# A change to a kernel

A Trainium2 kernel in Tile. Each change is traced through the code before it is run; then its result is given, and at the end why.

## The inputs

From the reference program:

~~~python
D_MODEL = 1024
BATCH = 1
SEQ = 1024
DEPTH = 1
HEAD_DIM = 64
N_HEADS = D_MODEL // HEAD_DIM
N_KV_HEADS = N_HEADS // 4
ATTN_WIDTH = N_HEADS * HEAD_DIM
KV_WIDTH = N_KV_HEADS * HEAD_DIM
WINDOW = 128
BLOCK = 128
ROT_DIM = HEAD_DIM // 4
ROPE_THETA = 500000.0
RNN_WIDTH = D_MODEL
RNN_BLOCK_WIDTH = 256
RNN_N_BLOCKS = RNN_WIDTH // RNN_BLOCK_WIDTH
LRU_C = 8.0
CONV_WIDTH = 4
NORM_EPS = 1e-6
SPLIT_SIZES = (ATTN_WIDTH, KV_WIDTH, KV_WIDTH, ATTN_WIDTH,
               RNN_WIDTH, RNN_WIDTH,
               D_MODEL, D_MODEL)
IN_WIDTH = sum(SPLIT_SIZES)
SPLIT_POINTS = tuple(int(v) for v in np.cumsum(SPLIT_SIZES)[:-1])
kernel_name = "hybrid_swa_sink_rglru_gated_block"
_drawn_inputs = setup_inputs
def setup_inputs(seed: int = 0) -> dict:
    key = jax.random.key(seed)
    ks = jax.random.split(key, 20)
    f32 = jnp.float32
    nrm = lambda k, shape, scale: jax.random.normal(k, shape, f32) * scale
    s = jax.nn.sigmoid(jnp.zeros(()))
    del s
    a_c = jax.random.uniform(ks[12], (DEPTH, RNN_WIDTH), f32, 0.9, 0.999)
    a_base = a_c ** (1.0 / LRU_C)
    lam = jnp.log(a_base) - jnp.log1p(-a_base)
    return {
        "x": nrm(ks[0], (BATCH, SEQ, D_MODEL), 1.0),
        "c": nrm(ks[1], (BATCH, D_MODEL), 1.0),
        "positions": jnp.broadcast_to(jnp.arange(SEQ, dtype=jnp.int32), (BATCH, SEQ)),
        "w_ada": nrm(ks[2], (DEPTH, D_MODEL, 3 * D_MODEL), 0.1 * D_MODEL ** -0.5),
        "b_ada": nrm(ks[3], (DEPTH, 3 * D_MODEL), 0.01),
        "norm_g": 1.0 + nrm(ks[4], (DEPTH, D_MODEL), 0.02),
        "w_in": nrm(ks[5], (DEPTH, D_MODEL, IN_WIDTH), D_MODEL ** -0.5),
        "attn_sinks": nrm(ks[6], (DEPTH, N_HEADS), 0.5),
        "conv_w": nrm(ks[7], (DEPTH, CONV_WIDTH, RNN_WIDTH), CONV_WIDTH ** -0.5),
        "conv_b": nrm(ks[8], (DEPTH, RNN_WIDTH), 0.01),
        "rg_wa": nrm(ks[9], (DEPTH, RNN_N_BLOCKS, RNN_BLOCK_WIDTH, RNN_BLOCK_WIDTH), RNN_BLOCK_WIDTH ** -0.5),
        "rg_ba": nrm(ks[10], (DEPTH, RNN_WIDTH), 0.01),
        "rg_wx": nrm(ks[11], (DEPTH, RNN_N_BLOCKS, RNN_BLOCK_WIDTH, RNN_BLOCK_WIDTH), RNN_BLOCK_WIDTH ** -0.5),
        "rg_bx": nrm(ks[13], (DEPTH, RNN_WIDTH), 0.01),
        "rg_lambda": lam,
        "w_attn_proj": nrm(ks[14], (DEPTH, ATTN_WIDTH, D_MODEL), ATTN_WIDTH ** -0.5),
        "w_rnn_proj": nrm(ks[15], (DEPTH, RNN_WIDTH, D_MODEL), RNN_WIDTH ** -0.5),
        "w_out": nrm(ks[16], (DEPTH, D_MODEL, D_MODEL), D_MODEL ** -0.5),
        "final_g": 1.0 + nrm(ks[17], (D_MODEL,), 0.02),
    }
def setup_inputs(seed=0):
    import zlib
    import numpy as np
    out = dict(_drawn_inputs(seed))
    spreads = {}
    factors = {'b_ada': 8.0,
     'norm_g': 8.0,
     'attn_sinks': 64.0,
     'conv_b': 200.0,
     'rg_wa': 64.0,
     'rg_ba': 64.0,
     'rg_wx': 5.856,
     'rg_bx': 200.0,
     'rg_lambda': 42.784,
     'w_attn_proj': 8.0,
     'final_g': 25.71}
    for name, (base, spread) in spreads.items():
        noise = np.random.default_rng([zlib.crc32(name.encode()), seed]).standard_normal(out[name].shape)
        drawn = base * np.exp(spread * noise) if base else spread * noise
        out[name] = __import__('jax').numpy.asarray(drawn.astype(out[name].dtype))
    for name, factor in factors.items():
        out[name] = (out[name] * factor).astype(out[name].dtype)
    return out
~~~

## The kernel

This version passes the check below. Parts that the changes do not touch are left out, as marked.

~~~python
import math
from contextlib import ExitStack, nullcontext
from itertools import chain
import numpy as np
import concourse.bass as bass
import concourse.tile as tile
from concourse import mybir
from concourse.masks import make_identity
from concourse._compat import with_exitstack
F32 = mybir.dt.float32
F32R = mybir.dt.float32r
U32 = mybir.dt.uint32
# ... lines 13 to 18 left out
P = 128
S = 1024
D = 1024
KC = 8
HALF = 512
NH = 16
NG = 4
# ... lines 26 to 28 left out
PK_C, PK_BSH, PK_BSC, PK_NG, PK_CW, PK_CB, PK_BA, PK_BX, PK_LAM = (
# ... lines 30 to 38 left out
SL = [slice(0, HALF), slice(HALF, S)]
@with_exitstack
def tile_hybrid_block(ctx, tc, x, pk, rows, posr, posi, invf, c_row, w_ss, w_gate, w_main, w_v,
                      w_g, w_ap, w_rp, w_out, out):
    nc = tc.nc
    V, A, G, T = nc.vector, nc.scalar, nc.gpsimd, nc.tensor
    def dma(dst, src, eng=nc.sync):
        dst, src = (a.bitcast(F32) if a.dtype == F32R else a for a in (dst, src))
        return eng.dma_start(dst, src)
# ... lines 48 to 51 left out
    def pool(st, name, bufs=1, **kw):
        return st.enter_context(tc.tile_pool(name=name, bufs=bufs, reuse_waits="tile", **kw))
    const = ctx.enter_context(tc.tile_pool(name="const", bufs=1))
    w_ctx = ExitStack()
    pad = w_ctx.enter_context(tc.tile_pool(name="pad", bufs=1, side="right"))
    pad.tile([P, PAD_R // 4], F32, name="pad_r")
    wp = w_ctx.enter_context(tc.tile_pool(name="wp", bufs=1, side="right"))
    pb_ctx = ExitStack()
    pb = pb_ctx.enter_context(tc.tile_pool(name="pb", bufs=1, space=PSUM, side="right"))
# ... lines 61 to 66 left out
    def pcol(base, i):
        return pk_t[:, base + i:base + i + 1]
# ... lines 69 to 75 left out
    def cast(dst, src, scale=1.0):
        if scale == 1.0:
            A.copy(dst[0][:], src)
        else:
            A.activation(dst[0][:], src, AF.Copy, scale=scale)
    def rest(dst, src, scale=1.0):
        if scale == 1.0:
            V.tensor_tensor(out=dst[1][:], in0=src, in1=f32(dst[0][:]), op=ALU.subtract)
        else:
            V.scalar_tensor_tensor(out=dst[1][:], in0=src, scalar=scale, in1=f32(dst[0][:]),
                                   op0=ALU.mult, op1=ALU.subtract)
    def split(dst, src, scale=1.0):
        cast(dst, src, scale)
        rest(dst, src, scale)
        return dst
    def load_w(src, scale=1.0):
        t = [load_half(src[:, SL[i]]) for i in range(2)]
        return [split(slot(), t[i], scale) for i in range(2)]
    cs_d = tc.dram_tile([24, S], F32, name="cs_d")
    cs4_d = tc.dram_tile([24, 4, S], F32, name="cs4_d")
    k_d = tc.dram_tile([512, S], F32, name="k_d")
    v_d = tc.dram_tile([P, 8, NG, 64], F32, name="v_d")
    vs_d = [tc.dram_tile([P, 8, P], F32, name=f"vs_d{g}") for g in range(NG)]
    dv_d = [tc.dram_tile([P, 8, P], F32, name=f"dv_d{g}") for g in range(NG)]
    gate_d = tc.dram_tile([1, D], F32, name="gate_d")
    q_d = [tc.dram_tile([512, S], F32, name=f"q_d{g}") for g in range(NG)]
    ga_d = [tc.dram_tile([2, P, S], F32, name=f"ga_d{g}") for g in range(NG)]
    sma_d = [tc.dram_tile([P, S], F32, name=f"sma_d{c}") for c in range(KC)]
    smr_d = [tc.dram_tile([P, S], F32, name=f"smr_d{c}") for c in range(KC)]
    yh_d = [tc.dram_tile([P, S], F32, name=f"yh_d{c}") for c in range(KC)]
    yl_d = [tc.dram_tile([P, S], F32, name=f"yl_d{c}") for c in range(KC)]
    sgr_d = [tc.dram_tile([P, S], F32, name=f"sgr_d{c}") for c in range(KC)]
# ... lines 108 to 117 stand in the diff
                a = hba.tile([P, HALF], F32R, name=f"{nm}a{kc}")
                b = b12.tile([P, HALF], F32R, name=f"{nm}b{kc}")
                lst.append([a[:], b[:]])
# ... lines 121 to 126 stand in the diff
          hx.tile([P, S], F32, tag="X", name="xT") for kc in range(KC)]
    def mm_k(ps, w, kc, terms="hl", xh=hh, xl=hl):
        h, l = w[kc // 4]
        c0 = (kc % 4) * P
        w_h, w_l = h[:, c0:c0 + P], l[:, c0:c0 + P]
        prods = [(w_h, xh), (w_l, xh)] if "h" in terms else []
        if "l" in terms:
            prods.append((w_h, xl))
        for ww, xx in prods:
            for hf in range(2):
                mm = T.matmul(ps[hf], ww, xx[kc][hf],
                              start=(kc == 0 and ww is w_h and xx is xh),
                              stop=(kc == KC - 1 and xx is xl))
        return mm
    def new_ps():
        t = psm.tile([P, 1024], F32, tag="main", name="pmain")
        return [t[:, SL[0]], t[:, SL[1]]]
    with ExitStack() as st:
        sp = st.enter_context(tc.tile_pool(name="start", bufs=1, side="right"))
# ... lines 146 to 156 left out
        for hf in range(2):
            T.matmul(bk[hf], one_row[:], c_row_t[:, SL[hf]], start=True, stop=True)
            A.copy(c_bc[:, SL[hf]], bk[hf])
# ... lines 160 to 167 left out
        def load_xt(i):
            t = sp.tile([P, D], F32, tag="xt", name="xt", bufs=10)
            dma(t[:], x[i * P:(i + 1) * P, :])
            xt.append(t)
# ... lines 172 to 176 left out
        def modulate(kc):
# ... lines 178 to 184 left out
            V.scalar_tensor_tensor(out=g1, in0=mods[:, 8 + kc:9 + kc],
                                   scalar=bsc1[:, kc:kc + 1], in1=pcol(PK_NG, kc),
                                   op0=ALU.add, op1=ALU.mult)
            V.tensor_tensor(out=shf, in0=shf, in1=pcol(PK_BSH, kc), op=ALU.add)
            return g1, shf
        def load_start(i):
            w = load_w(w_main[i], 0.125 if i == 2 else 1.0)
            starts.append((w, new_ps() if i < 2 else bk[2:]))
# ... lines 193 to 210 left out
        a1 = sub("a1", ang[:], t2[:])
        t1 = rnd("t1", a1[:], 2.0 ** 9)
        a0 = sub("a0", a1[:], t1[:])
# ... lines 214 to 217 left out
        def weighted(name, which):
            t = tiny(name)
            for i, (piece, unit) in enumerate(pieces):
# ... lines 221 to 255 left out
        for hf in range(2):
# ... lines 257 to 271 left out
            for kc in range(KC):
# ... lines 273 to 276 left out
                A.copy(xT[kc][:, SL[hf]], pt)
# ... lines 278 to 282 left out
        for a in range(3):
            dma(cs_d[a * 8:(a + 1) * 8, :].rearrange("f (b t) -> (f b) t", b=16),
                csn[:, a, :], G)
        dma(cs4_d, cs_d.unsqueeze(1).to_broadcast([24, 4, S]), G)
        for kc in range(KC):
# ... lines 288 to 296 left out
            for hf in range(2):
                last = A.copy(hh[kc][hf], xT[kc][:, SL[hf]])
            for hf in range(2):
                V.tensor_tensor(out=hl[kc][hf], in0=xT[kc][:, SL[hf]], in1=f32(hh[kc][hf]),
# ... lines 301 to 313 left out
    order.enter_context(tc.manual_schedule(engines={ET.PE, ET.Activation, ET.DVE, ET.Pool,
                                                    ET.SP}))
    hn = pool(h_ctx, "hn")
    nh = [hn.tile([P, S], F32R, name=f"nh{i}") for i in range(KC)]
    stp = pool(h_ctx, "stp")
    nl = [None] * KC
    B11 = [(hh[i][0], hl[i][0]) for i in range(4)]
    B21 = [(hh[i + 4][0], hl[i + 4][0]) for i in range(4)]
    B22 = [(hh[i + 4][1], hl[i + 4][1]) for i in range(4)]
    NT1, NT3, NT4, T2 = [], [], [], []
    def differences(i):
        b11, b12_ = xT[i][:, SL[0]], xT[i][:, SL[1]]
        b21, b22 = xT[i + 4][:, SL[0]], xT[i + 4][:, SL[1]]
        G.tensor_tensor(out=b11, in0=b11, in1=b12_, op=ALU.subtract)
        G.tensor_tensor(out=b12_, in0=b12_, in1=b22, op=ALU.subtract)
        G.tensor_tensor(out=b22, in0=b22, in1=b11, op=ALU.add)
        G.tensor_tensor(out=b21, in0=b21, in1=b22, op=ALU.subtract)
    def make_operands(i):
# ... lines 332 to 335 left out
        NT1.append((nh[i][:, SL[0]], nl[i][:, SL[0]]))
        NT3.append((nh[i][:, SL[1]], nl[i][:, SL[1]]))
        NT4.append((nh[i + 4][:, SL[0]], nl[i + 4][:, SL[0]]))
        T2.append((nh[i + 4][:, SL[1]], nl[i + 4][:, SL[1]]))
    W = {}
# ... lines 341 to 344 left out
    G.memset(ctab[64:128, :], 1.0)
    W["mgt"] = const.tile([P, P], U32, name="mgt")
    mf = rpp.tile([P, HALF], F32, tag="rh", name="mf", bufs=2)[:, :P]
    G.memset(mf, 1.0)
    G.affine_select(out=mf, in_=mf, pattern=[[1, P]], compare_op=ALU.is_gt, fill=0.0, base=0,
                    channel_multiplier=-1)
    G.tensor_copy(W["mgt"][:], mf)
    for b in range(2):
        dma(ctab[b * 32:(b + 1) * 32, :], cs4_d[0:8].rearrange("f j t -> (f j) t"), G)
    dma(stab[0:32, :], cs4_d[16:24].rearrange("f j t -> (f j) t"), G)
    dma(stab[32:64, :], cs4_d[8:16].rearrange("f j t -> (f j) t"), G)
    def blk(w=HALF):
        return stp.tile([P, HALF], F32, tag="c", name="c", bufs=5)[:, :w]
    def rope_a(src, th, dst):
        t = {}
        def f1():
# ... lines 361 to 363 left out
            V.tensor_tensor(out=t["ra"], in0=src(), in1=ctab[:, SL[th]], op=ALU.mult)
        def f2():
            sw = t["sw"][0:64, :]
            V.tensor_tensor(out=sw, in0=sw, in1=stab[:, SL[th]], op=ALU.mult)
            V.tensor_tensor(out=t["ra"][0:64, :], in0=t["ra"][0:64, :], in1=sw, op=ALU.add)
        return [("AD", 1.16, 0.69, f1), ("D", 0, 1.38, f2)] + rope_b(
            lambda: t["ra"], th, dst, 0)
    def rope_b(src, th, dst, r0=P):
# ... lines 372 to 375 left out
        def f2():
            t["l"] = rpp.tile([P, HALF], F32R, tag="rl", name="rlo", bufs=2)
            V.tensor_tensor(out=t["l"][:], in0=src(), in1=f32(t["h"][:]), op=ALU.subtract)
            dma(dst[r0:r0 + P, SL[th]], t["h"][:])
            dma(dst[r0 + 2 * P:r0 + 3 * P, SL[th]], t["l"][:])
        return [("A", 0.62, 0, f1), ("D", 0, 0.69, f2)]
    def now(*lists):
        for steps in zip(*lists):
            for st_ in steps:
                st_[3]()
    class Load:
        pe = act = dve = 0.0
    def put(st_):
        Load.act = max(Load.act, Load.pe) + st_[1]
        Load.dve = max(Load.dve, Load.pe) + st_[2]
        st_[3]()
    fixed = {}
    waiting = [], []
    def background(d):
        for n, todo in enumerate(waiting * 3):
            while todo and callable(todo[0]) and todo[0]():
                todo.pop(0)
            if not todo or callable(todo[0]):
                continue
            group, end = todo[0], Load.pe + d + (2.8 if n == 0 else 2.2 if n == 1 or "rush" in W else 0.0)
            a, v = (sum(st_[k] for st_ in group) for k in (1, 2))
            if (not a or max(Load.act, Load.pe) + a <= end) and (
                    not v or max(Load.dve, Load.pe) + v <= end):
                for st_ in todo.pop(0):
                    put(st_)
    def slots(d):
        t = []
        def f():
            t.append(W["slot"])
            return W["slot"] >= t[0] + d
        return f
    def at_slot(t, *steps):
        for i, st_ in enumerate(steps):
            for one in st_ if isinstance(st_, list) else [st_]:
                fixed.setdefault(t + i, []).append(one)
    SLOT, GATE = 2.75, 5.5
    def product(ps, w, b, first=True):
        h, l = w
        for kc in range(4):
            c = slice(kc * P, (kc + 1) * P)
            for i, (ww, xx_) in enumerate(((h, 0), (l, 0), (h, 1))):
# ... lines 422 to 424 left out
    class Pair:
        def __init__(self, c, sinks, scale=1.0):
            self.c, self.sinks, self.scale = c, sinks, scale
        def place(self, s, par, last):
            b1, b2, b3 = bk[0], bk[1 + par], bk[3]
            R, O, sc = {}, {}, self.scale
            self.ops, self.banks = O, (b1, b2, b3, bk[2 - par])
            def load(n):
                i, j = int(n[1]) - 1, int(n[2]) - 1
                return "S", 0, 0, lambda: R.__setitem__(
                    n, load_half(w_main[self.c + i][:, SL[j]]))
            def tsum(dst, a, b, op):
                def f():
                    R[dst] = wp.tile([P, HALF], F32, tag="ws", name="ws", bufs=3)[:]
                    V.tensor_tensor(out=R[dst], in0=R[a], in1=R[b], op=op)
# ... lines 440 to 445 left out
            def lo(n):
                return "D", 0, 0.69, lambda: rest(O[n], R[n], sc)
            SUB, ADD = ALU.subtract, ALU.add
            at_slot(s - 6, [load("A11"), load("A21")], load("A22"), load("A12"))
            at_slot(s - 2, [hi("A11"), tsum("S1", "A21", "A22", ADD)],
                    [hi("S1"), lo("A11"), tsum("S2", "S1", "A11", SUB)],
                    [lo("S1"), tsum("S3", "A21", "A11", SUB)],
                    hi("S2"),
                    [hi("A12"), lo("S2"), tsum("S4", "S2", "A12", SUB)],
                    [hi("S4"), lo("A12")], [hi("S3"), lo("S4")], lo("S3"))
            at_slot(s + (5 if last else 7), hi("A22"), lo("A22"))
# ... lines 457 to 462 left out
            at_slot(s + 1, ("A", 0.58, 0, lambda: A.copy(b1, b2)))
            at_slot(s + 2, keep("p5", b3))
            at_slot(s + 4, keep("u2", b2))
            at_slot(s + 5, *self.sinks["C11"](lambda: b1))
# ... lines 467 to 473 left out
            at_slot(s + 6, join(d12, "C12", lambda: T_["u2"][:], lambda: b3),
                    *k12(lambda: T_["C12"]))
            at_slot(s + 7, join(d22, "C22", lambda: b2, lambda: T_["p5"][:]),
                    *k22(lambda: T_["C22"]))
            if last:
                def add():
                    V.tensor_tensor(out=T_["u2"][:], in0=T_["u2"][:], in1=self.banks[3], op=ADD)
                at_slot(s + 7, keep("u2", b2), ("D", 0, 0.69, add),
                        *self.sinks["C21"](lambda: T_["u2"][:]))
            else:
                at_slot(s + self.sinks.get("late", 10), *self.sinks["C21"](lambda: b2))
# ... lines 485 to 489 left out
    behind = []
    def store(dst, src):
        if "att" in W:
            behind.append(lambda: dma(dst, src))
        else:
            dma(dst, src)
    def flush():
        while behind:
            behind.pop(0)()
    def tanh_sinks(dst, silu):
        def steps(j, th):
            def sink(s):
                t = {}
                def f1():
# ... lines 504 to 510 stand in the diff
                    store(dst[j][:, SL[th]], t["t"])
                return [("A", 0.62, 0, f1)] + ([("D", 0, 0.69, f2)] if silu else [])
            return sink
        return {"C11": steps(0, 0), "C12": (blk, steps(0, 1)), "C21": steps(1, 0),
                "C22": (blk, steps(1, 1))}
    def place(pairs):
        for i, p in enumerate(pairs):
            p.place(7 * i, i % 2, i == len(pairs) - 1)
    def run(pairs, extra):
        n = len(pairs)
        for t in range(-6, 7 * n + 14):
            i, k = divmod(t, 7)
            q = {0: (0, "A11", B11, 1, True), 1: (0, "S1", NT1, 2, True),
                 2: (-1, "A22", NT4, 1, False), 3: (0, "S2", T2, 1, False),
# ... lines 525 to 529 left out
            if 0 <= i + q[0] < n and t <= 7 * n:
                d = extra()
                p = pairs[i + q[0]]
# ... lines 533 to 535 left out
            for st_ in fixed.pop(t, ()):
                put(st_)
# ... lines 538 to 543 left out
    def open_rnn():
        rope_ctx.close()
        W["rn"] = pool(rn_ctx, "rnn")
    def xr_sinks(hb):
        xr = {}
        def row(ic):
            if "rn" not in W:
                open_rnn()
            if ic not in xr:
                xr[ic] = W["rn"].tile([P, S], F32, tag="xa", name="xr", bufs=2)
            return xr[ic]
        def copy(ic):
            return lambda s: [("A", 0.58, 0, lambda: A.copy(row(ic)[:, SL[0]], s()))]
        def half(ic):
            return lambda: row(ic)[:, SL[1]]
        def conv(ic):
            def add(s):
                c, t = 2 * hb + ic, {}
                x_ = xr[ic]
                def base():
                    t["xc"] = W["rn"].tile([P, S], F32, tag="xc", name="xc", bufs=2)
                    A.activation(t["xc"][:], x_[:], AF.Identity,
                                 scale=pcol(PK_CW + 24, c), bias=pcol(PK_CB, c))
                def tap(k):
                    o = t["xc"][:, 3 - k:]
                    V.scalar_tensor_tensor(out=o, in0=x_[:, :S - 3 + k],
                                           scalar=pcol(PK_CW + 8 * k, c), in1=o,
                                           op0=ALU.mult, op1=ALU.add)
                def hi():
                    t["h"] = W["rn"].tile([P, S], F32R, tag="xa", name="xch", bufs=2)
                    A.copy(t["h"][:], t["xc"][:])
                def lo():
                    t["l"] = W["rn"].tile([P, S], F32R, tag="xcl", name="xcl", bufs=2)
                    V.tensor_tensor(out=t["l"][:], in0=t["xc"][:], in1=f32(t["h"][:]),
# ... lines 578 to 584 stand in the diff
                waiting[1].extend([slots(1), [("A", 1.06, 0, hi)], slots(1),
                                   [("D", 0, 1.22, lo)]])
                if ic == 1:
                    waiting[1].extend(split0 + [lambda: start_gates(hb)])
            return add
        def c12(s):
            return []
        first = copy(0)
        other = copy(1)
        return {"C11": first, "C12": (half(0), lambda s: [("N", 0, 0, lambda: conv(0)(s))]),
                "C22": (half(1), lambda s: []),
                "C21": lambda s: other(s) + [("N", 0, 0, lambda: conv(1)(s))]}
    gq = []
    def gate_weights(hb, oc):
        t = {}
        def f0():
            t["r"] = load_half(w_g[2 * hb + oc])
        def f1():
            t["w"] = slot()
            cast(t["w"], t["r"])
        def f2():
            rest(t["w"], t["r"])
            W["gw", hb, oc] = t["w"]
            W["ready", hb, oc] = max(Load.act, Load.dve) + 0.4
        return [("S", 0, 0, f0)], [[("A", 0.62, 0, f1)], slots(1), [("D", 0, 0.69, f2)]]
    def ask(hb, oc):
        if ("g", (hb, oc)) not in W and (hb, oc) not in gq:
            gq.append((hb, oc))
        return ("g", (hb, oc)) in W
    def start_gates(hb):
# ... lines 615 to 629 stand in the diff
        if not gq or Load.pe < W.get(("ready", *gq[0]), 1e9):
            return 0.0
        hb, oc = gq.pop(0)
        wh, wl = W["gw", hb, oc]
        res = []
        for which in range(2):
            ps = psm.tile([P, 1024], F32, tag="main", name="pgate")
            for ic in range(2):
                h_, l_ = W["xc", hb, ic][:2]
                c0 = which * 256 + ic * P
                for i, (ww, xx_) in enumerate(((wh, h_), (wl, h_), (wh, l_))):
                    for hf in range(2):
                        W["pe"] = T.matmul(ps[:, SL[hf]], ww[:, c0:c0 + P], xx_[:, SL[hf]],
                                           start=(ic == 0 and i == 0),
                                           stop=(ic == 1 and i == 2))
            res.append(ps)
        W["g", (hb, oc)] = res
# ... lines 647 to 665 stand in the diff
            A.activation(tl("av"), t["rz"][:], AF.Exp, scale=-1.0)
        def a5():
            A.activation(t["rz"][:], t["av"][:], AF.Square)
        def d3():
            V.scalar_tensor_tensor(out=t["th"][:], in0=t["rz"][:], scalar=1.0, in1=t["th"][:],
                                   op0=ALU.add, op1=ALU.mult)
        def a6():
            A.activation(t["th"][:], t["th"][:], AF.Sqrt, scale=2.0 ** 20)
        def d4():
            V.scalar_tensor_tensor(out=t["it"][:], in0=t["th"][:], scalar=2.0 ** -10,
                                   in1=t["it"][:], op0=ALU.mult, op1=ALU.mult)
            dma(tl("gg", "th"), sgr_d[c])
        def d5():
            V.tensor_tensor_scan(out=t["rz"][:], data0=t["av"][:], data1=t["it"][:],
                                 initial=0.0, op0=ALU.mult, op1=ALU.add)
        def d6():
            V.tensor_tensor(out=t["rz"][:], in0=t["rz"][:], in1=t["gg"][:], op=ALU.mult)
        def a7():
            A.copy(tl("yh", "av", F32R), t["rz"][:])
            dma(yh_d[c], t["yh"][:], G if c == KC - 1 else nc.sync)
        def d7():
            V.tensor_tensor(out=tl("yl", "it", F32R), in0=t["rz"][:], in1=f32(t["yh"][:]),
                            op=ALU.subtract)
            dma(yl_d[c], t["yl"][:], G if c == KC - 1 else nc.sync)
        return [[[("A", 2.4, 0, a1)]], [[("A", 1.11, 0, a2), ("D", 0, 1.28, d1)]],
                [[("A", 2.35, 0, a3)], [("D", 0, 1.22, d2)]],
                [[("A", 1.06, 0, a4), ("A", 1.06, 0, a5)]], [[("D", 0, 1.22, d3)]],
                [[("A", 2.35, 0, a6)]], [[("D", 0, 1.22, d4)], [("D", 0, 2.29, d5)]],
                [[("D", 0, 1.22, d6)]], [[("A", 1.05, 0, a7)]], [[("D", 0, 1.22, d7)]]]
    def gate_row():
# ... lines 696 to 704 left out
        def step(c):
# ... lines 706 to 708 left out
            elif c == 0:
                V.tensor_scalar(out=t["acc"][:], in0=t[c][:], scalar1=pcol(PK_C, c),
                                scalar2=None, op0=ALU.mult)
            else:
                V.scalar_tensor_tensor(out=t["acc"][:], in0=t[c][:], scalar=pcol(PK_C, c),
                                       in1=t["acc"][:], op0=ALU.mult, op1=ALU.add)
        def last():
            psg = psm.tile([P, 1024], F32, tag="main", name="psg")
            for hf in range(2):
                T.matmul(psg[0:1, SL[hf]], pcol(PK_NG, 0), t["acc"][:, SL[hf]], start=True,
# ... lines 719 to 727 left out
        def spare(base):
            return pk_t[:, base:base + 8]
# ... lines 730 to 745 left out
        def lam_1():
# ... lines 747 to 751 left out
            V.memset(pcol(PK_NG, 0), 1.0)
        start()
        waiting[0].append(slots(5))
        todo = [[("A", 1.5, 0, lam_a)], [("D", 0, 1.0, lam_0)]]
        todo += [[("D", 0, 1.05, lambda j=j: [lam_j(j - i) for i in range(3)])]
                 for j in (8, 5, 2)]
        todo += [[("D", 0, 0.6, lam_1)]]
        for c in range(KC + 1):
            waiting[0].append([("D", 0, 1.28, lambda c=c: step(c))])
            if c + 2 <= KC:
                waiting[0].extend([slots(1), [("S", 0, 0, lambda c=c: load(c + 2))]])
            waiting[0].extend(todo[c:c + 1] or [slots(1)])
        waiting[0].extend([[("N", 0, 0, last)], slots(2), [("D", 0, 2.0, out_row)]])
    def v_prep(g):
# ... lines 766 to 775 left out
        def f2():
            for n_ in ("vs", "dv"):
                t[n_] = vpp.tile([P, 8, P], F32R, tag=n_, name=n_)
            A.copy(t["vs"][:, :, 0:64], t["v"][:])
            A.copy(t["dv"][:, :, 0:64], t["d"][:])
        def f3():
            for n_, d_, dst in (("v", "vs", vs_d), ("d", "dv", dv_d)):
                V.tensor_tensor(out=t[d_][:, :, 64:128], in0=t[n_][:],
                                in1=f32(t[d_][:, :, 0:64]), op=ALU.subtract)
                dma(dst[g], t[d_][:])
        waiting[1].extend([[("S", 0, 0, f0)], slots(4 if g else 7), [("D", 0, 0.85, f1)],
                           [("A", 1.24, 0, f2)], [("D", 0, 1.38, f3)]])
    at_ctx, psx_ctx = ExitStack(), ExitStack()
    at = psx = None
    U = {}
# ... lines 791 to 794 left out
        at = pool(at_ctx, "at", side="right")
# ... lines 796 to 798 left out
        load_kq(0)
        load_kq(1)
        load_v(0)
    def load_kq(m):
        g, t0 = m // 4, (m % 4) * 256
        ks = at.tile([P, 2, 384], F32R, tag="ks", name="ks", bufs=2)
        kv = k_d.rearrange("(b a r j) t -> j (a r) b t", b=2, a=2, r=32, j=4)[g]
        lo = P if t0 == 0 else 0
        for rep in range(2):
            dma(ks[rep * 64:(rep + 1) * 64, :, lo:], kv[:, :, t0 - P + lo:t0 + 256])
        qs = at.tile([P, 4, 256], F32R, tag="qs", name="qs", bufs=2)
        dma(qs[:], q_d[g].rearrange("(a j) t -> a j t", j=4)[:, :, t0:t0 + 256])
        U["kq", m] = ks, qs
    def load_v(m):
# ... lines 813 to 821 stand in the diff
        U["p", u] = px, at.tile([P, 2, 4], F32, tag="small", name="small", bufs=4)
        gs = slice(u // 8 * 4, u // 8 * 4 + 4)
        G.tensor_copy(px[:, :, P:P + 1], W["sink"][:, gs].unsqueeze(2))
    def scores(u):
        g, n = u // 8, u % 8
        ks, qs = U["kq", u // 2]
        qc = slice((n % 2) * P, (n % 2 + 1) * P)
        k0 = (n % 2) * P
        s_full = psx.tile([P, 1024], F32, tag="s", name="s_ps")
        s_ps = s_full[:].rearrange("p (j k) -> p j k", j=4)
        for j in range(4):
            o = s_ps[:, j, :] if n else s_ps[:, j, P:]
            for b in range(2):
                W["pe"] = T.matmul(o, qs[:, j, qc], ks[:, b, k0 + (0 if n else P):k0 + 256],
# ... lines 836 to 842 left out
    def maxima_d(u):
# ... lines 844 to 848 left out
        else:
            G.affine_select(out=p, in_=p, pattern=[[0, 4], [-1, P]], compare_op=ALU.is_ge,
                            fill=-1e30, base=0, channel_multiplier=1)
        V.tensor_reduce(out=sm[:, 0, :], in_=px[:], axis=AX.X, op=ALU.max, negate=True)
    def weights_a(u):
        s_ps, px, sm = U["s", u]
        for j in range(4):
            A.activation(px[:, j, :], px[:, j, :], AF.Exp, bias=sm[:, 0, j:j + 1],
# ... lines 857 to 869 left out
    def split_a(u):
        phc = at.tile([P, 4, P], F32R, tag="phc", name="phc")
        A.copy(phc[:], U["t", u][0][:])
        U["t", u].append(phc)
# ... lines 874 to 878 left out
    def masks(u):
        phc, plc = U["m", u]
        ms = []
        if u % 8:
            for s_, tag in ((phc, "phm"), (plc, "plm")):
                d_ = at.tile([P, 4, P], F32R, tag=tag, name=tag)
                G.affine_select(out=d_[:], in_=f32(s_[:]), pattern=[[0, 4], [1, P]],
                                compare_op=ALU.is_ge, fill=0.0, base=0,
                                channel_multiplier=-1)
                ms.append(d_)
        U["m", u] = [phc, plc], ms
    def values(u):
        n = u % 8
        vs, dv = U["v", u // 2]
        full, masked = U.pop(("m", u))
        prods = [((vs if n else dv)[:, n % 2, :], m) for m in full]
        prods += [(dv[:, n % 2, :], m) for m in masked]
        pv = psx.tile([P, 4 * P], F32, tag="v", name="pv")
        for i, (b, m) in enumerate(prods):
# ... lines 898 to 902 left out
    def join_a(u):
# ... lines 904 to 907 left out
        U["pv", u].append(ob)
# ... lines 909 to 917 left out
    yh, yl = [None] * KC, [None] * KC
    rp_acc, R, O = [], {}, {}
    def load_r(e):
        src = w_rp[e] if e < KC else w_ap[e - KC]
        R[e] = [load_half(src[:, SL[i]]) for i in range(2)]
    later_a, later_d = [], []
    def prep_r(e, i):
        def f1():
            O[e, i] = slot()
            cast(O[e, i], R[e][i])
        later_a.append(f1)
        later_d.append(lambda: rest(O[e, i], R[e][i]))
        if "att" not in W:
            do_later()
    def do_later():
        for todo in (later_a, later_d):
            while todo:
                todo.pop(0)()
    def load_y(c):
        if c < 2:
            hs, ls = [[t[2 * c + i][0] for i in range(2)] for t in (hh, hl)]
            for i in range(2):
                dma(hs[i], yh_d[c][:, SL[i]])
# ... lines 941 to 950 stand in the diff
        h_ctx.close()
# ... lines 952 to 958 stand in the diff
            for kc in (2 * kc2, 2 * kc2 + 1):
                W["pe"] = mm_k([rp_acc[c % 2][:, t] for t in SL], (O.get((c, 0)), O.get((c, 1))),
                               kc, xh=yh, xl=yl)
        def finish(c):
            def f():
                flush()
                t = W["tout"].tile([P, S], F32, tag="rp", name="rp32")
                A.copy(t[:], rp_acc[c % 2][:])
                store(tr_d[c], t[:])
            later_a.append(f)
            if "att" not in W:
# ... lines 970 to 976 stand in the diff
            if i in (1, 2, 3, 4):
                load_y(i + 3)
            if i in (1, 2):
                prep_r(i - 1, 1)
            if i in (6, 10):
                finish(0 if i == 6 else 1)
            if i >= 8 and k == 1 and c > 2:
                finish(c - 1)
            if i % 4 == 2:
                load_r((i + 2) // 4 + 1)
            if i >= 4 and i % 4 < 2:
                prep_r((i + 4) // 4, i % 4)
            yield
        finish(7)
    AH, AL = [], []
    def a_alloc():
        for g in range(NG):
            for lst, nm in ((AH, "ah"), (AL, "al")):
                if lst is AL and g == 3:
# ... lines 996 to 998 left out
                    lst.append([[t[2 * a + i][:] for i in range(2)] for a in range(2)])
                else:
                    t = W["hpool"].tile([P, 2, S], F32R, tag="H", name=nm)
                    lst.append([[t[:, a, t_] for t_ in SL] for a in range(2)])
                    U[nm, g] = t
    def load_gq(m):
        g, t0 = m // 4, (m % 4) * 256
        t = load_half(ga_d[g].rearrange("a p t -> p a t")[:, :, t0:t0 + 256])
        U["gq", m] = t.rearrange("p (a t) -> p a t", a=2)
    def a_prep(m):
        g, t0 = m // 4, (m % 4) * 256
        y = U.pop(("yq", m))
        def f1():
            gq = U.pop(("gq", m))
            V.tensor_tensor(out=y[:], in0=y[:], in1=gq, op=ALU.mult)
# ... lines 1014 to 1017 left out
        def f3():
            h = f32(U["ah", g][:, :, t0:t0 + 256])
            if g < 3:
                V.tensor_tensor(out=U["al", g][:, :, t0:t0 + 256], in0=y[:], in1=h,
                                op=ALU.subtract)
            else:
                for a in range(2):
                    o = AL[g][a][t0 // HALF][:, t0 % HALF:t0 % HALF + 256]
                    V.tensor_tensor(out=o, in0=y[:, a, :], in1=h[:, a, :], op=ALU.subtract)
        return f1, f2, f3
    C_GA, C_XR, C_GR, C_MA, C_MR = 10, 18, 26, 34, 42
    MA = [Pair(C_MA + 2 * g, tanh_sinks(sma_d[2 * g:2 * g + 2], False)) for g in range(NG)]
    MR = [Pair(C_MR + 2 * g, tanh_sinks(smr_d[2 * g:2 * g + 2], False)) for g in range(NG)]
    GA = [Pair(C_GA + 2 * g, tanh_sinks(ga_d[g], True)) for g in range(NG)]
# ... lines 1032 to 1040 stand in the diff
            o = ps[i // 2][:, (i % 2) * 256:(i % 2) * 256 + 256]
            ts_ = slice(i * P, (i + 1) * P)
            wh, wl = wv[kc // 2]
            cols = slice((kc % 2) * 256, (kc % 2) * 256 + 256)
            T.matmul(o, hh[kc][th][:, ts_], wh[:, cols], start=(kc == 0), stop=False)
            T.matmul(o, hh[kc][th][:, ts_], wl[:, cols], start=False, stop=False)
            T.matmul(o, hl[kc][th][:, ts_], wh[:, cols], start=False, stop=(kc == KC - 1))
    def v_store(ps, th):
        for i in range(2):
            vv = wp.tile([P, HALF], F32, tag="ws", name="vv", bufs=3)
            A.copy(vv[:], ps[i])
            dma(v_d[:, th * 4 + 2 * i:th * 4 + 2 * i + 2].rearrange("p n g c -> p n (g c)"),
                vv[:].rearrange("p (n c) -> p n c", n=2))
    def begin(*slots_):
        for t in slots_:
            for st_ in fixed.pop(t, ()):
                put(st_)
    for i in range(4):
        differences(i)
    place(pairs)
    rv = [load_half(w_v[i // 2][:, SL[i % 2]]) for i in range(4)]
    rq = [load_half(w_main[3][:, SL[i]]) for i in range(2)]
# ... lines 1063 to 1066 left out
    def part(i, rope, dst):
        return [rope(lambda hf=hf: starts[i][1][hf], hf, dst) for hf in range(2)]
# ... lines 1069 to 1074 left out
    wq.append(split(slot(), rq[1], 0.125))
# ... lines 1076 to 1084 left out
    for kc in range(KC):
        mm_k(ps_q, wq, kc)
    now(*[rope_b(lambda hf=hf: ps_q[hf], hf, q_d[0]) for hf in range(2)])
    T.matmul(bk[0], hh[0][0][:, 0:P], hh[0][0], start=True, stop=True)
    b12_ctx.close()
    Load.act = Load.dve = 0.0
    W["vpp"] = pool(rope_ctx, "vp", side="right")
    for g in range(NG):
        v_prep(g)
    gate_row()
    steps = run(pairs, extra)
    for _ in range(7 * (len(pairs) - N_ATT) - 4):
        next(steps)
    while any(waiting):
        next(steps)
    rn_ctx.close()
    open_attn()
    W["att"] = True
    while W["slot"] < 7 * (len(pairs) - N_ATT) + 1:
# ... lines 1104 to 1112 stand in the diff
            if W["slot"] == s_last + 7:
                break
        for _ in steps:
            pass
        flush()
        yield from rp_steps()
    more = fill()
    KEEP = 2
    left = 7 * len(pairs) - W["slot"] + 32
    def piece():
        nonlocal left
        left -= 1
        next(more)
    late, high, loaded = [], [], {}
    for u in range(32 + 3):
        todo = (left - KEEP + (35 - u) // 2) // (35 - u)
# ... lines 1129 to 1134 left out
        low = [steps_[2] for steps_ in high]
        while high:
            high.pop(0)[1]()
        for _ in range(todo):
# ... lines 1139 to 1154 left out
        if "hpool" in W:
            for f in low:
                f()
            if late and ("gq", late[0]) in U and u >= loaded[late[0]] + 2:
                high.append(a_prep(late.pop(0)))
                high[0][0]()
        do_later()
        if u >= 3 and u % 2 == 0:
            late.append((u - 3) // 2)
# ... lines 1164 to 1168 left out
    del W["att"]
    for steps_ in high:
        steps_[1]()
        steps_[2]()
# ... lines 1173 to 1181 left out
    load_r(10)
    prep_r(9, 0)
    order.close()
    hpool, ypool = W["hpool"], W["yp"]
    psy = pool(ctx, "psy", bufs=2, space=PSUM)
# ... lines 1187 to 1191 left out
    tpool = pool(ctx, "tpool", bufs=2)
# ... lines 1193 to 1198 left out
    def load_wo(k, pool, tag):
# ... lines 1200 to 1203 left out
        h_, l_ = t[:, 0, :], t[:, 1, :]
        A.copy(h_, w32[:])
        V.tensor_tensor(out=l_, in0=w32[:], in1=f32(h_), op=ALU.subtract)
        wo[k] = (h_, l_)
    def ap_k(ps, c, kcs):
        for kc in kcs:
            mm_k([ps[:, t] for t in SL], (O[KC + c, 0], O.get((KC + c, 1))), kc, xh=ahh, xl=alh)
    aps = [new_ps(), new_ps()]
    ap_k(aps[0], 0, range(6))
    prep_r(9, 1)
# ... lines 1214 to 1216 left out
    for c in range(KC):
        if c < 2:
            ps = aps[c]
        else:
            ps = new_ps()
            if c + 1 < KC:
                load_r(KC + c + 1)
            prep_r(KC + c, 0)
            prep_r(KC + c, 1)
            ap_k(ps, c, range(KC))
        s_ = tpool.tile([P, S], F32, tag="ss", name="sma", bufs=2)
        dma(s_[:], sma_d[c])
        t = tpool.tile([P, S], F32, tag="tt", name="tt", bufs=2)
        dma(t[:], tr_d[c])
        r_ = tpool.tile([P, S], F32, tag="sr", name="smr", bufs=1)
        dma(r_[:], smr_d[c])
        V.scalar_tensor_tensor(out=t[:], in0=r_[:], scalar=1.0, in1=t[:], op0=ALU.add,
                               op1=ALU.mult)
# ... lines 1235 to 1241 stand in the diff
                [m[:, SL[0]], m[:, SL[1]]] for m in
                [ypool.tile([P, S], F32R, tag="Y", name=n_) for n_ in ("mh", "ml")]]
        for i in range(2):
            A.copy(mh[c][i], t[:, SL[i]])
        for i in range(2):
            V.tensor_tensor(out=ml[c][i], in0=t[:, SL[i]], in1=f32(mh[c][i]), op=ALU.subtract)
        if c in (3, 5):
            load_wo((c - 3) // 2, tpool, "T")
    w_ctx.close()
    tail = pool(ctx, "tail", bufs=2)
    tail1 = pool(ctx, "tail1")
    fg_bc = tail1.tile([P, D], F32, name="fg_bc")
    dma(fg_bc[:], rows[0:1, D:2 * D].to_broadcast([P, D]))
    for k in range(2, KC):
# ... lines 1256 to 1258 left out
    def out_k(ps, t, k, sls=halves):
        th, ts_ = t // 4, slice(t % 4 * P, (t % 4 + 1) * P)
        h_, l_ = wo[k]
        for lhs, w in ((mh, h_), (mh, l_), (ml, h_)):
            for sl in sls:
                T.matmul(ps[:, sl], lhs[k][th][:, ts_], w[:, sl],
                         start=(k == 0 and w is h_ and lhs is mh),
                         stop=(k == KC - 1 and lhs is ml))
    xos = []
    def load_x(t):
        xo = tail.tile([P, D], F32, tag="xo", name="xo", bufs=4)
        dma(xo[:], x[t * P:(t + 1) * P, :])
        xos.append(xo)
    def finish(pss, t, sls):
# ... lines 1273 to 1275 left out
        for i, (ps, sl) in enumerate(zip(pss, sls)):
# ... lines 1277 to 1288 left out
        else:
            lo, hi = slice(0, HALF), slice(HALF, D)
            G.tensor_tensor(out=xo[:, lo], in0=xo[:, lo], in1=fg_bc[:, lo], op=ALU.mult)
            A.activation(o[:, lo], xo[:, lo], AF.Copy, scale=fs[:, 5:6])
# ... lines 1293 to 1295 left out
            dma(out[t * P:(t + 1) * P, lo], o[:, lo], A)
# ... lines 1297 to 1299 left out
    for lo, hi in ((0, 4), (4, 8)):
        for t in range(3):
            for k in range(lo, hi):
# ... lines 1303 to 1318 left out
def _main_cols():
# ... lines 1320 to 1322 left out
    def quad(base):
        for rr in (r1, r2):
            cols.extend(base + 64 * j + d for d in rr for j in range(4))
# ... lines 1326 to 1328 left out
    cols.extend(range(1536, 1536 + 5 * 1024))
# ... lines 1330 to 1381 left out
~~~

## The check

Each version is built for the chip and then run in the instruction-level simulator with its race detector on. The run must end, and the outputs must be finite and agree with the reference within bounds. A version can fail by a data race, a semaphore race, a deadlock, NaN or inf, wrong values, a read of memory that it has not written, or a refusal by the build. The simulator fills memory that was never written with NaN and refuses most reads of bytes that still belong to an earlier tile. Tile gives a tile its slot at its first write; tiles of one tag take their slots in the order in which the code first writes them, while other ready work may be reordered; a deadlock over slots is found when the kernel is built.

## Change 1, to the kernel above

~~~diff
--- before.py
+++ after.py
@@ -108,10 +108,10 @@
     tr_d = [tc.dram_tile([P, S], F32, name=f"tr_d{c}") for c in range(KC)]
     hba = ctx.enter_context(tc.tile_pool(name="hba", bufs=1))
     h_ctx = ExitStack()
-    hb = h_ctx.enter_context(tc.tile_pool(name="hb", bufs=1))
+    hb = ctx.enter_context(tc.tile_pool(name="hb", bufs=1))
     b12_ctx = ExitStack()
     b12 = b12_ctx.enter_context(tc.tile_pool(name="b12", bufs=1, side="right"))
-    hh, hl = [], []
+    hh, hl, whole = [], [], {}
     for kc in range(KC):
         for lst, nm in ((hh, "hh"), (hl, "hl")):
             if kc < 4:
@@ -121,6 +121,7 @@
             else:
                 a = hb.tile([P, S], F32R, name=f"{nm}{kc}")
                 lst.append([a[:, SL[0]], a[:, SL[1]]])
+                whole[nm, kc] = a[:]
     xx = b12_ctx.enter_context(tc.tile_pool(name="xx", bufs=1, side="right"))
     hx = h_ctx.enter_context(tc.tile_pool(name="hx", bufs=8))
     xT = [xx.tile([P, S], F32, name=f"xT{kc}") if kc % 4 == 3 else
@@ -504,7 +505,7 @@
                     t["t"] = blk()
                     A.activation(t["t"], s(), AF.Tanh, scale=0.5)
                     if not silu:
-                        store(dst[j][:, SL[th]], t["t"])
+                        dma(dst[j][:, SL[th]], t["t"], A if "att" in W else nc.sync)
                 def f2():
                     V.scalar_tensor_tensor(out=t["t"], in0=t["t"], scalar=1.0, in1=s(),
                                            op0=ALU.add, op1=ALU.mult)
@@ -578,7 +579,8 @@
                                     op=ALU.subtract)
                     W["xc", hb, ic] = (t["h"], t["l"], t["xc"])
                 taps = [("D", 0, 1.28, lambda k=k: tap(k)) for k in (2, 1, 0)]
-                waiting[1].extend([[("A", 1.06, 0, base)], slots(1), *[[t_] for t_ in taps]])
+                waiting[1].extend([lambda: c < 2 or ("used", c - 2) in W,
+                                   [("A", 1.06, 0, base)], slots(1), *[[t_] for t_ in taps]])
                 load0, split0 = gate_weights(hb, 0)
                 if ic == 1:
                     waiting[1].append(load0)
@@ -615,15 +617,26 @@
         load1, split1 = gate_weights(hb, 1)
         c0, c1 = after_gates(hb, 0), after_gates(hb, 1)
         waiting[0].append(lambda: ask(hb, 0))
-        one, two = [], [lambda: ask(hb, 1)]
-        for todo, steps_ in ((one, c0), (two, c1)):
-            for i, step in enumerate(steps_):
-                todo.extend(step + ([slots(1)] if hb < 3 else []))
-                if todo is one and i == 3:
-                    todo.append(lambda: gq.append((hb, 1)) or True)
-        if hb == 3:
-            one.insert(0, lambda: W.setdefault("rush", True))
-        waiting[0].extend(one + two)
+        if hb < 3:
+            one, two = [], [lambda: ask(hb, 1)]
+            for todo, steps_ in ((one, c0), (two, c1)):
+                for i, step in enumerate(steps_):
+                    todo.extend(step + [slots(1)])
+                    if todo is one and i == 3:
+                        todo.append(lambda: gq.append((hb, 1)) or True)
+            waiting[0].extend(one + two)
+        else:
+            one, two = ([[[st_] for group in step for st_ in group] for step in steps_]
+                        for steps_ in (c0, c1))
+            (a1, (a2, d1), (a3, d2), (a4, a5), (d3,), (a6,), (d4, d5), (d6,), (a7,),
+             (d7,)) = one
+            (b1, (b2, e1), (b3, e2), (b4, b5), (e3,), (b6,), (e4, e5), (e6,), (b7,),
+             (e7,)) = two
+            waiting[0].extend(
+                [lambda: W.setdefault("rush", True), *a1, a2, d1,
+                 lambda: gq.append((hb, 1)) or True, a3, d2, a4, a5, lambda: ask(hb, 1), *b1,
+                 d3, b2, e1, b3, e2, b4, b5, a6, e3, d4, b6, d5, e4, d6, a7, e5, d7, e6, b7,
+                 e7])
         waiting[1].extend([load1, slots(2)] + split1)
         return True
     def extra():
@@ -647,19 +660,25 @@
         return GATE
     def after_gates(hb, oc):
         c, t = 2 * hb + oc, {}
+        beside = {"rz": "xa", "it": "xa", "th": "xcl", "av": "xcl"} if c == KC - 1 else {}
         def tl(n, tag=None, dt=F32):
-            t[n] = W["rn"].tile([P, S], dt, tag=tag or n, name=n)
+            tag = tag or n
+            t[n] = W["rn"].tile([P, S], dt, tag=beside.get(tag, tag), name=n,
+                                bufs=2 if beside else 1)
             return t[n][:]
         def a1():
+            if beside:
+                tl("it")
             A.activation(tl("rz"), W["g", (hb, oc)][0][:], AF.Sigmoid, bias=pcol(PK_BA, c))
         def a2():
-            A.activation(tl("it"), W["g", (hb, oc)][1][:], AF.Sigmoid, bias=pcol(PK_BX, c))
+            A.activation(t["it"][:] if beside else tl("it"), W["g", (hb, oc)][1][:], AF.Sigmoid, bias=pcol(PK_BX, c))
         def d1():
             V.scalar_tensor_tensor(out=t["rz"][:], in0=t["rz"][:], scalar=pcol(PK_BSH, c),
                                    in1=rbig[:], op0=ALU.mult, op1=ALU.max)
         def d2():
             V.tensor_tensor(out=t["it"][:], in0=t["it"][:], in1=W["xc", hb, oc][2][:],
                             op=ALU.mult)
+            W["used", c] = True
         def a3():
             A.activation(tl("th"), t["rz"][:], AF.Tanh)
         def a4():
@@ -813,9 +832,9 @@
         g, n0 = m // 4, (m % 4) * 2
         vs = at.tile([P, 2, P], F32R, tag="vs", name="vs", bufs=2)
         dv = at.tile([P, 2, P], F32R, tag="dv", name="dv", bufs=2)
-        dma(dv[:], dv_d[g][:, n0:n0 + 2, :])
+        dma(dv[:], dv_d[g][:, n0:n0 + 2, :], G)
         lo = 0 if n0 else 1
-        dma(vs[:, lo:, :], vs_d[g][:, n0 - 1 + lo:n0 + 1, :])
+        dma(vs[:, lo:, :], vs_d[g][:, n0 - 1 + lo:n0 + 1, :], G)
         U["v", m] = vs, dv
     def sink(u):
         px = at.tile([P, 4, P + 1], F32, tag="p", name="p", bufs=3)
@@ -941,10 +960,12 @@
                 dma(ls[i], yl_d[c][:, SL[i]])
             yh[c], yl[c] = hs, ls
             return
-        h_ = W["yp"].tile([P, S], F32R, tag="Y", name="yh")
-        l_ = W["yp"].tile([P, S], F32R, tag="Y", name="yl")
-        dma(h_[:], yh_d[c])
-        dma(l_[:], yl_d[c])
+        if c < 6:
+            h_, l_ = whole["hh", c + 2], whole["hl", c + 2]
+        else:
+            h_, l_ = (W["yp"].tile([P, S], F32R, tag="Y", name=n_)[:] for n_ in ("yh", "yl"))
+        dma(h_, yh_d[c])
+        dma(l_, yl_d[c])
         yh[c] = [h_[:, SL[0]], h_[:, SL[1]]]
         yl[c] = [l_[:, SL[0]], l_[:, SL[1]]]
     def rp_steps():
@@ -952,7 +973,7 @@
         pb_ctx.close()
         psr = pool(ctx, "psr", space=PSUM, side="right")
         rp_acc.extend(psr.tile([P, S], F32, name=f"rp{i}") for i in range(2))
-        W["yp"] = pool(ctx, "ypool", bufs=12)
+        W["yp"] = pool(ctx, "ypool", bufs=4)
         W["tout"] = pool(ctx, "tout", bufs=1)
         W["hpool"] = pool(ctx, "hpool", bufs=7)
         def part(c, kc2):
@@ -970,7 +991,6 @@
                 do_later()
         seq = [(c, k) for k in range(4) for c in range(2)]
         seq += [(c, k) for c in range(2, KC) for k in range(4)]
-        load_y(2)
         load_y(3)
         for i, (c, k) in enumerate(seq):
             part(c, k)
@@ -1032,9 +1052,8 @@
     GR = [Pair(C_GR + 2 * g, tanh_sinks(sgr_d[2 * g:2 * g + 2], True)) for g in range(NG)]
     XR = [Pair(C_XR + 2 * h, xr_sinks(h)) for h in range(4)]
     Q = [None] + [Pair(2 + 2 * g, rope_q(g), 0.125) for g in range(1, NG)]
-    pairs = [Q[1], MA[0], Q[2], MA[1], Q[3],
-             XR[0], GR[0], GR[1], XR[1], MA[2], GR[2], MR[0], XR[2], MR[1], MR[2], MA[3],
-             XR[3], GR[3]] + GA + MR[3:]
+    pairs = [Q[1], MA[0], Q[2], MA[1], Q[3], XR[0], GR[0], GA[0], XR[1], GR[1], GA[1], GR[2],
+             XR[2], GA[2], GA[3], GR[3], XR[3], MA[2], MA[3]] + MR
     N_ATT = 1
     def v_product(ps, th):
         for kc, i in [(kc, i) for j in range(2) for kc in range(KC) for i in (j, j + 2)]:
@@ -1104,9 +1123,10 @@
         next(steps)
         flush()
     s_last = 7 * len(pairs) - 7
-    at_slot(s_last + 2, ("N", 0, 0, lambda: load_r(0)), ("N", 0, 0, lambda: load_y(0)),
-            ("N", 0, 0, lambda: load_r(1)), ("N", 0, 0, lambda: load_y(1)),
-            ("N", 0, 0, lambda: prep_r(0, 0)), ("N", 0, 0, lambda: prep_r(1, 0)))
+    at_slot(s_last + 2, [("N", 0, 0, lambda: load_r(0)), ("N", 0, 0, lambda: load_y(0))],
+            ("N", 0, 0, lambda: load_y(1)), ("N", 0, 0, lambda: load_r(1)), [],
+            [("N", 0, 0, lambda: prep_r(0, 0)), ("N", 0, 0, lambda: load_y(2))],
+            ("N", 0, 0, lambda: prep_r(1, 0)))
     def fill():
         for _ in steps:
             yield
@@ -1235,7 +1255,7 @@
         V.scalar_tensor_tensor(out=s_[:], in0=s_[:], scalar=1.0, in1=ps[:], op0=ALU.add,
                                op1=ALU.mult)
         V.tensor_tensor(out=t[:], in0=t[:], in1=s_[:], op=ALU.add)
-        if c < 2:
+        if c < 6:
             mh[c], ml[c] = yh[c], yl[c]
         else:
             mh[c], ml[c] = [
~~~

### Trace

1. The hunks in order.
 - (a) `hb` moves from `h_ctx` to `ctx`, and `whole` records hh/hl 4..7, [P,1024] each.
 - (b) The non-silu tanh sinks now use `dma(..., A if "att" in W else nc.sync)`.
 - (c) A conv's `base` waits at build time for `("used", c-2)`.
 - (d) `start_gates` gets a hand-interleaved order for hb=3.
 - (e) For c=7, `after_gates` takes its tiles from tags `xa` and `xcl`, bufs 2. `d2` sets `used`.
 - (f) `load_v` issues on Pool.
 - (g) `load_y` puts c=2..5 into `whole`; `ypool` goes from 12 to 4.
 - (h) `pairs` is reordered, the at_slot list at `s_last` changes, and mh/ml reuse yh/yl for c<6.

2. Space for (a) and (g). `hb` holds 8 tiles of 4 KiB, 32 KiB. The old `ypool` was 12*4 = 48 KiB. Now 32 KiB stays and `ypool` takes 16 KiB, again 48. Stack order holds: `hba`, `hb`, then `hx`, `hn`, `stp` in `h_ctx`, which closes above `hb`. The sum is unchanged.

3. Does `load_y(2)` overwrite hh[4]/hl[4] before the last reader? These are `B21[0]` and `B22[0]`. For 23 pairs `s_last` = 154. The table of later products is left out, but preparation fixes their order. A12 lo is at s+3, S4 lo at s+4, S3 lo at s+5, and A22 for the last pair at s+5. One product per slot gives A12 at s+4, S4 at s+5, S3 at s+6, A22 at s+7. By the seven-product scheme A12 takes B21, S4 takes B22, S3 takes NT3, and A22 takes NT4 (printed). `at_slot(t, *steps)` puts list element i at t+i: `load_y(0)` at s+2, `load_y(1)` at s+3, `load_r(1)` at s+4, nothing at s+5, `load_y(2)` at s+6. The write follows S4 by a slot, and Tile adds the wait on PE. `load_y(0)` and `load_y(1)` write `B11` tiles, read at s. All three are in order.

4. `load_y(3)` to `load_y(5)` write hh/hl 5..7 from `rp_steps`, after the pairs. Indices: c=5 gives `whole["hh", 7]`, which exists. c=6,7 need 4 `Y` tiles, which is bufs 4. `h_` is now an AP, `dma` bitcasts it, and the slicing is legal. Each `load_y` precedes its part: i=0 uses y0 and y1; i=2 uses y2 and y3, loaded at s+6 and before the loop; i=4 uses y4 and y5, issued at i=1 and i=2; y6 and y7 are issued at i=3 and i=4 for i=6.

5. mh/ml for c<6 overwrite yh/yl. Their last readers are the r-projection parts, ending before `finish(7)`, while the c loop comes later. For c=6,7 the four `Y` tiles replace yh/yl 6,7, all dead. Could AL[3] (lines left out) also hold `Y` slots? In the passing code mh/ml for c=2..6 took, in code order, 10 of 12 slots before the last `ap_k`, which leaves too few for four half-size `Y` tiles alive to that point, unless Tile reorders there. AL[3] therefore likely lies elsewhere.

6. (b): only MR[3] runs under `att`. The DMA follows its `A.activation` on the same engine and Tile waits on the activation. The destination rows have one writer, and the readers in the tail depend on it. ACT is an HWDGE issuer according to the Trainium skill's DMA page, and no cast is involved. Nothing is left over for `flush` here.

7. (c): can the build-time wait stick? conv(hb,1) needs `d2` of after_gates(hb-1,1), which needs gw(hb-1,1), queued in `waiting[1]` by `start_gates(hb-1)`. XR pairs stand at indices 5, 8, 12, 16, as before, so s = 35, 56, 84, 112. conv(0,1) is queued at 46 and conv(1,1) at 67. In between come one base, three taps, hi and lo, twice, and one load and split of gate weights, with three passes per slot; 21 slots suffice for start_gates(0) to append load1/split1 first. For hb=2 and 3 the spans are 28 each (67 to 95, 95 to 123). conv(hb,0) needs only oc=0's `d2`, which does not need gw(hb-1,1). The added DVE work from GA sinks is 4*0.69 per 19.25 of slot time. No cycle is seen.

8. New pair order against DRAM readers: `d4` reads `sgr_d[c]`. GR0 s=42 is stored by 53. GR1 s=63 is stored by 74, its row 2 by 71. conv(1,1) starts at 67 and needs its slots plus gate steps with `slots(1)`, so d4(2) lies past 75. GR2 s=77 ends by 88, before conv(2,1) at 95. GR3 s=105 ends at 116, before conv(3,1) at 123. All of GA, MA and MR still occur once each, 23 in total, and `N_ATT` still leaves MR[3] last.

9. (d) unpacking: each step list flattens to one-step groups: 1,2,2,2,1,1,2,1,1,1, matching the ten targets. Order for c=6 is a1,a2,d1,a3,d2,a4,a5,d3,a6,d4,d5,d6,a7,d7: right. For c=7: b1,b2,e1,b3,e2,b4,b5,e3,b6,e4,e5,e6,b7,e7: right. b1 stands after `ask(hb, 1)`. The (3,1) gates are queued after a1 and a2 have read the PSUM tiles of (3,0).

10. (e), c=7 slots. `rz` and `it` take the two `xa` slots of xch(3,0) and xch(3,1), last read by gates (3,1), already issued before b1. `it` is created in a1 but first written in a2; nobody reads it between. `th` and `av` take the `xcl` slots freed by the same matmuls. `gg` (tag th, so xcl) follows d4, the last reader of `th`. `yh` (av, so xcl) comes after d5 released `av` and d6 released `gg`. `yl` (it, so xa) in d7 reads `rz`: would it need rz's own slot? `it` was last read in d5, so a slot is free. c=6 keeps its bufs=1 tags, and none is shared with c=7.

11. (f): a Pool DMA may wait for `values` of two m earlier, and Pool also makes `masks` for `values`. With bufs 2, load_v(m) waits on values(2m-3), whose masks are one step older in the pipeline. The lines placing `load_v` are left out; the printed parts show no inversion. Data is F32 on both sides, so no cast.

12. Weighing: the riskiest new access is `load_y(2)` into live B21/B22 storage, closed by its place at s+6 after S4. Next are c=7's `yl` slot, closed by d5 releasing `it`, and `load_v` on Pool, which rests partly on unprinted lines. No fault follows; the forecast is a pass, with a slot deadlock the remaining risk.

Verdict before the run: it passes the check (chance of passing: 80 in 100).

### Result

The version passed the check. It also gave the right result on a Trainium2 chip.

## Why change 1 passed

A near version deadlocked:

~~~text
DeadlockException: Deadlock detected!
Tile xc_3712 (needed by I-3713, InstActivation from kernel.py::566) is waiting for a slot of tag 'xc' (without tag= or offset=, a tile's tag is its name) of pool 'rnn' (bufs=2); all of that tag's slots are held by xc_3016, xc_3543.
If the tiles on a line above must be live at the same time, raise bufs= for their tag or give some of them another tag.
  line 1396, in kernel: with tile.TileContext(nc, schedule_with_timeline_sim=True) as tc:
~~~

From that version to this one:

~~~diff
--- before.py
+++ after.py
@@ -580,5 +580,6 @@
                     W["xc", hb, ic] = (t["h"], t["l"], t["xc"])
                 taps = [("D", 0, 1.28, lambda k=k: tap(k)) for k in (2, 1, 0)]
-                waiting[1].extend([[("A", 1.06, 0, base)], slots(1), *[[t_] for t_ in taps]])
+                waiting[1].extend([lambda: c < 2 or ("used", c - 2) in W,
+                                   [("A", 1.06, 0, base)], slots(1), *[[t_] for t_ in taps]])
                 load0, split0 = gate_weights(hb, 0)
                 if ic == 1:
@@ -678,4 +679,5 @@
             V.tensor_tensor(out=t["it"][:], in0=t["it"][:], in1=W["xc", hb, oc][2][:],
                             op=ALU.mult)
+            W["used", c] = True
         def a3():
             A.activation(tl("th"), t["rz"][:], AF.Tanh)
~~~

The `xc` tag of pool `rnn` has `bufs=2`. In each chunk `base` makes the first write of `t["xc"]`, and `d2` reads `W["xc", hb, oc][2]` much later. The third tile therefore needs the tile of c-2 to be finished with. `order` is a `manual_schedule` over ACT and DVE, so both run in the order the code issues them. If `base` of c goes out before `a2` and `d2` of c-2, ACT stops at `base` for the slot; `d2`, which would free it, needs the `it` that a later `a2` on ACT writes. That is a cycle.

`lambda: c < 2 or ("used", c - 2) in W` holds `base` back until `d2` has set `W["used", c] = True`. The near version lacks only these two lines, and its message names the case: `xc_3712`, needed by activation I-3713, waits while `xc_3016` and `xc_3543` hold both slots. I-3713 is `base`, since only `base` makes a tile of tag `xc`, and it writes it with an activation. The message does not name chunks; that `xc_3016`, the lower-numbered holder, is the tile of c-2 is inferred from the order in which the code makes the tiles.

The rule on slots comes from the message, the order from the code. The kernel before the change also lacked the guard and passed; likely its emission timing, with other pairs around XR, put `d2` first. The guard itself could stick if conv(hb,1) entered `waiting[1]` before the second gate weights of hb-1; the build shows it does not.

The trace in hindsight. Step 7 came nearest: it asked whether the new wait can stick, and its pair starts 35, 56, 84, 112 and conv slots 46, 67, 95, 123 recount correctly. It never named what the wait prevents, the two-slot `xc` cycle. Its "21 slots suffice" was an estimate; the build settles that the guard opens.

Step 6 is false at "only MR[3] runs under `att`". MR[2] has s = 147 and its C21 sink stands at 157, while `W["att"] = True` precedes the loop up to slot 155. The DMA still follows its activation on ACT, so the finding survives.

Step 3 took the operands of A12 and S4 from left-out lines, and step 11 the place of `load_v`; the run found no fault in either. Step 5's 10 of 12 slots recounts.

To carry over. When pairs are reordered under a manual schedule and a tag has two slots, check that one of the two tiles that hold them can be finished with first: neither its last reader nor any instruction that reader depends on may be queued behind the first write of tile c, or behind work that waits for that write; for a build-time guard, check also that nothing it waits for is queued behind it.
